# Softmax normalisation of the dilated and MLA heads deferred from the probability rows to the output-projection load, with row sums and output halves passed through DRAM

A Trainium2 kernel in Tile, reviewed for correctness before it was run.

## The reference

~~~python
import math
import jax
import jax.numpy as jnp
from jax import lax
import numpy as np
D_MODEL = 1024
BATCH = 1
SEQ = 1024
DEPTH = 2
ROPE_THETA = 10000.0
NORM_EPS = 1e-6
QBLK = 128
NEG = -1e30
A_HEADS = 6
A_HEAD_DIM = 64
A_CONFIGS = ((128, 1), (512, 4), (2048, 16))
B_HEADS = 6
B_NOPE = 64
B_ROPE = 32
B_V = 64
B_Q_LORA = 384
B_KV_LORA = 128
C_HEADS = 4
C_QK = 32
C_V = 2 * C_QK
C_SUBLN_EPS = 1e-5
A_WIDTH = A_HEADS * A_HEAD_DIM
B_WIDTH = B_HEADS * B_V
C_WIDTH = C_HEADS * C_V
MIX_WIDTH = A_WIDTH + B_WIDTH + C_WIDTH
IN_SPLITS = (A_WIDTH, A_WIDTH, A_WIDTH,
             B_Q_LORA, B_KV_LORA, B_ROPE,
             C_HEADS * 2 * C_QK, C_HEADS * 2 * C_QK, C_WIDTH)
IN_COLS = int(sum(IN_SPLITS))
D_FF = 4 * D_MODEL
kernel_name = "hybrid_dilated_mla_diffattn_block"
def rmsnorm(x, g, eps=NORM_EPS):
    xf = x.astype(jnp.float32)
    y = xf * lax.rsqrt(jnp.mean(xf * xf, axis=-1, keepdims=True) + eps)
    return (y * g.astype(jnp.float32)).astype(x.dtype)
def rope_tables(seq, dim):
    half = dim // 2
    inv = 1.0 / (ROPE_THETA ** (jnp.arange(half, dtype=jnp.float32) / half))
    ang = jnp.arange(seq, dtype=jnp.float32)[:, None] * inv[None, :]
    return jnp.cos(ang), jnp.sin(ang)
def apply_rope(x, cos, sin):
    half = x.shape[-1] // 2
    xf = x.astype(jnp.float32)
    x1, x2 = xf[..., :half], xf[..., half:]
    return jnp.concatenate([x1 * cos - x2 * sin, x1 * sin + x2 * cos], axis=-1).astype(x.dtype)
def to_heads(t, n_heads):
    b, s, _ = t.shape
    return t.reshape(b, s, n_heads, -1).transpose(0, 2, 1, 3)
def from_heads(t):
    b, h, s, d = t.shape
    return t.transpose(0, 2, 1, 3).reshape(b, s, h * d)
def banded_attn(q, k, v, span, scale):
    b, g, n, dh = q.shape
    nb = n // span
    qb = q.reshape(b, g, nb, span, dh)
    kb = k.reshape(b, g, nb, span, dh)
    vb = v.reshape(b, g, nb, span, v.shape[-1])
    def with_prev(t):
        prev = jnp.pad(t[:, :, :-1], ((0, 0), (0, 0), (1, 0), (0, 0), (0, 0)))
        return jnp.concatenate([prev, t], axis=3)
    kk, vv = with_prev(kb), with_prev(vb)
    s = jnp.einsum('bgnqd,bgnkd->bgnqk', qb, kk).astype(jnp.float32) * scale
    qi = jnp.arange(span)[:, None]
    ki = jnp.arange(2 * span)[None, :]
    dist = qi + span - ki
    blk = jnp.arange(nb)[:, None, None]
    valid = (dist >= 0) & (dist <= span) & ((blk > 0) | (ki >= span))
    s = jnp.where(valid, s, NEG)
    lse = jax.nn.logsumexp(s, axis=-1)
    p = jnp.exp(s - lse[..., None])
    out = jnp.einsum('bgnqk,bgnkd->bgnqd', p.astype(v.dtype), vv)
    return out.reshape(b, g, n, -1), lse.reshape(b, g, n)
def dilated_attn(q, k, v, window, dilation, scale):
    b, h, s, dh = q.shape
    span = window // dilation
    unit = dilation * span
    sp = -(-s // unit) * unit
    sub = sp // dilation
    def split(t):
        t = jnp.pad(t, ((0, 0), (0, 0), (0, sp - s), (0, 0)))
        return t.reshape(b, h, sub, dilation, t.shape[-1]).transpose(0, 1, 3, 2, 4).reshape(b, h * dilation, sub, t.shape[-1])
    out, lse = banded_attn(split(q), split(k), split(v), span, scale)
    out = out.reshape(b, h, dilation, sub, -1).transpose(0, 1, 3, 2, 4).reshape(b, h, sp, -1)[:, :, :s]
    lse = lse.reshape(b, h, dilation, sub).transpose(0, 1, 3, 2).reshape(b, h, sp)[:, :, :s]
    return out, lse
def causal_attn(q, k, v, scale, coef):
    b, h, m, s, dq = q.shape
    nb = s // QBLK
    qb = q.reshape(b, h, m, nb, QBLK, dq).transpose(3, 0, 1, 2, 4, 5)
    kpos = jnp.arange(s)
    def one(args):
        qblk, i = args
        sc = jnp.einsum('bhmqd,bhmkd->bhmqk', qblk, k).astype(jnp.float32) * scale
        qpos = i * QBLK + jnp.arange(QBLK)
        sc = jnp.where(kpos[None, :] <= qpos[:, None], sc, NEG)
        p = jnp.einsum('bhmqk,m->bhqk', jax.nn.softmax(sc, axis=-1), coef)
        return jnp.einsum('bhqk,bhkd->bhqd', p.astype(v.dtype), v)
    out = lax.map(one, (qb, jnp.arange(nb)))
    return out.transpose(1, 2, 0, 3, 4).reshape(b, h, s, -1)
def mixer_dilated(qa, ka, va, cos64, sin64):
    q = apply_rope(to_heads(qa, A_HEADS), cos64, sin64)
    k = apply_rope(to_heads(ka, A_HEADS), cos64, sin64)
    v = to_heads(va, A_HEADS)
    scale = A_HEAD_DIM ** -0.5
    outs, lses = [], []
    for window, dilation in A_CONFIGS:
        o, l = dilated_attn(q, k, v, window, dilation, scale)
        outs.append(o)
        lses.append(l)
    w = jax.nn.softmax(jnp.stack(lses, axis=0), axis=0)
    out = jnp.sum(w[..., None].astype(v.dtype) * jnp.stack(outs, axis=0), axis=0)
    return from_heads(out)
def mixer_mla(cq, ckv, kr, q_norm_g, w_uq, kv_norm_g, w_ukv, cos32, sin32):
    b, s, _ = cq.shape
    qf = to_heads(rmsnorm(cq, q_norm_g) @ w_uq, B_HEADS)
    kvf = to_heads(rmsnorm(ckv, kv_norm_g) @ w_ukv, B_HEADS)
    q = jnp.concatenate([qf[..., :B_NOPE], apply_rope(qf[..., B_NOPE:], cos32, sin32)], axis=-1)
    k_rope = jnp.broadcast_to(apply_rope(kr, cos32, sin32)[:, None], (b, B_HEADS, s, B_ROPE))
    k = jnp.concatenate([kvf[..., :B_NOPE], k_rope], axis=-1)
    v = kvf[..., B_NOPE:]
    coef = jnp.ones((1,), jnp.float32)
    out = causal_attn(q[:, :, None], k[:, :, None], v, (B_NOPE + B_ROPE) ** -0.5, coef)
    return from_heads(out)
def mixer_diff(qc, kc, vc, lam_params, subln_g, lam_init, cos32, sin32):
    b, s, _ = qc.shape
    q = apply_rope(qc.reshape(b, s, C_HEADS, 2, C_QK).transpose(0, 2, 3, 1, 4), cos32, sin32)
    k = apply_rope(kc.reshape(b, s, C_HEADS, 2, C_QK).transpose(0, 2, 3, 1, 4), cos32, sin32)
    v = to_heads(vc, C_HEADS)
    lp = lam_params.astype(jnp.float32)
    lam = jnp.exp(jnp.sum(lp[0] * lp[1])) - jnp.exp(jnp.sum(lp[2] * lp[3])) + lam_init
    coef = jnp.stack([jnp.ones((), jnp.float32), -lam])
    out = causal_attn(q, k, v, C_QK ** -0.5, coef)
    out = rmsnorm(out, subln_g, C_SUBLN_EPS) * (1.0 - lam_init)
    return from_heads(out)
def setup_inputs(seed: int = 0) -> dict:
    key = jax.random.key(seed)
    ks = jax.random.split(key, 16)
    def nrm(k, shape, fan):
        return jax.random.normal(k, shape, jnp.float32) * (fan ** -0.5)
    def gain(k, shape):
        return 1.0 + 0.02 * jax.random.normal(k, shape, jnp.float32)
    return {
        "x": jax.random.normal(ks[0], (BATCH, SEQ, D_MODEL), jnp.float32),
        "ln1_g": gain(ks[1], (DEPTH, D_MODEL)),
        "w_in": nrm(ks[2], (DEPTH, D_MODEL, IN_COLS), D_MODEL),
        "mla_q_norm_g": gain(ks[3], (DEPTH, B_Q_LORA)),
        "mla_w_uq": nrm(ks[4], (DEPTH, B_Q_LORA, B_HEADS * (B_NOPE + B_ROPE)), B_Q_LORA),
        "mla_kv_norm_g": gain(ks[5], (DEPTH, B_KV_LORA)),
        "mla_w_ukv": nrm(ks[6], (DEPTH, B_KV_LORA, B_HEADS * (B_NOPE + B_V)), B_KV_LORA),
        "diff_lambda": 0.1 * jax.random.normal(ks[7], (DEPTH, 4, C_QK), jnp.float32),
        "diff_subln_g": gain(ks[8], (DEPTH, C_V)),
        "w_o": nrm(ks[9], (DEPTH, MIX_WIDTH, D_MODEL), MIX_WIDTH),
        "ln2_g": gain(ks[10], (DEPTH, D_MODEL)),
        "w_up": nrm(ks[11], (DEPTH, D_MODEL, D_FF), D_MODEL),
        "w_down": nrm(ks[12], (DEPTH, D_FF, D_MODEL), D_FF),
        "final_g": gain(ks[13], (D_MODEL,)),
    }
def reference(x, ln1_g, w_in, mla_q_norm_g, mla_w_uq, mla_kv_norm_g, mla_w_ukv,
              diff_lambda, diff_subln_g, w_o, ln2_g, w_up, w_down, final_g):
    s = x.shape[1]
    cos64, sin64 = rope_tables(s, A_HEAD_DIM)
    cos32, sin32 = rope_tables(s, C_QK)
    split_idx = [int(v) for v in np.cumsum(IN_SPLITS)[:-1]]
    for layer in range(DEPTH):
        lam_init = 0.8 - 0.6 * math.exp(-0.3 * layer)
        h = rmsnorm(x, ln1_g[layer])
        proj = h @ w_in[layer]
        qa, ka, va, cq, ckv, kr, qc, kc, vc = jnp.split(proj, split_idx, axis=-1)
        out_a = mixer_dilated(qa, ka, va, cos64, sin64)
        out_b = mixer_mla(cq, ckv, kr, mla_q_norm_g[layer], mla_w_uq[layer],
                          mla_kv_norm_g[layer], mla_w_ukv[layer], cos32, sin32)
        out_c = mixer_diff(qc, kc, vc, diff_lambda[layer], diff_subln_g[layer], lam_init, cos32, sin32)
        mixed = jnp.concatenate([out_a, out_b, out_c], axis=-1)
        x = x + mixed @ w_o[layer]
        u = rmsnorm(x, ln2_g[layer]) @ w_up[layer]
        x = x + jnp.square(jax.nn.relu(u)) @ w_down[layer]
    return rmsnorm(x, final_g)
_drawn_inputs = setup_inputs
def setup_inputs(seed=0):
    import zlib
    import numpy as np
    out = dict(_drawn_inputs(seed))
    spreads = {}
    factors = {'ln1_g': 3.273,
     'mla_q_norm_g': 8.0,
     'mla_kv_norm_g': 8.0,
     'diff_subln_g': 5.413,
     'final_g': 2.725}
    for name, (base, spread) in spreads.items():
        noise = np.random.default_rng([zlib.crc32(name.encode()), seed]).standard_normal(out[name].shape)
        drawn = base * np.exp(spread * noise) if base else spread * noise
        out[name] = jnp.asarray(drawn.astype(out[name].dtype))
    for name, factor in factors.items():
        out[name] = (out[name] * factor).astype(out[name].dtype)
    return out
~~~

## The kernel before

This version passed the check below.

Parts that the change does not touch are left out, as marked.

~~~python
import heapq
import math
from contextlib import ExitStack
import numpy as np
import concourse.bass as bass
import concourse.tile as tile
from concourse import mybir
from concourse._compat import with_exitstack
F32 = mybir.dt.float32
F32R = mybir.dt.float32r
I32 = mybir.dt.int32
AF = mybir.ActivationFunctionType
ALU = mybir.AluOpType
AX = mybir.AxisListType
P = 128
S = 1024
D = 1024
NT = 8
DEPTH = 2
DFF = 4096
IN = 2464
QA, KA, VA, CQ, CKV, KR, QC, KC, VC = 0, 384, 768, 1152, 1536, 1664, 1696, 1952, 2208
SC_A = 64 ** -0.5
SC_B = 96 ** -0.5
SC_C = 32 ** -0.5
BIG = 3.0e38
SLOTS = {'ht': (4096, 8), 'hs': (4096, 2), 'qkv': (12288, 2), 'big': (4096, 3), 'mx': (2048, 2), 'w': (2048, 16), 'p2': (2048, 2), 'pw': (4096, 5), 'stk': (4096, 9), 'tmp': (2048, 3), 'pp': (2048, 5), 'oo': (2048, 2), 'ms': (2048, 2)}
BANKS = {'s': 6, 'pt': 3, 'o': 2, 'x': 3, 'c': 6, 'l': 4, 'v': 3, 'f': 5, 'j': 8, 'u': 8, 't': 4, 'd': 8}
RANKS = (0, -10, 0, 0, 100)
LATE = 3700
RU = 'oo'
WB = -140
PG = (0, 3)
CHUNKS = ("A0", "C0", "C1", "A1", "A2")
SHARE = (3.0, 7.5, 7.5, 10.0)
WEIGHT = (0.794, 1.089, 1.186)
SPAN = (0.5, 0.7, 0.2, 0.7, 0.9)
PLAN = ((-1.3, 7), (9.8, 15), (14.3, 22.7), (22.7, 30.5), (31.2, 37.2), (37.5, 38.9), (40, 46.2), (45.5, 54.7), (58, 62.9), (62.3, 66))
LAG = 3
DEEP = 6000.0
WAYS = {'hi': 'g', 'hiact': 's', 'lo': 'vg', 'lop': 'g', 'evac': 'sv', 'norm': 'g', 'osum': 's', 'oadd': 'g', 'lsc': 'gs', 'rope': 'v', 'sq': 's', 'fadd': 'gv', 'fhi': 'sg', 'flo': 'vg', 'fnorm': 'sg', 'fevac': 'sv', 'fsnap': 's', 'fsq': 'sv'}
SHARED = 0.5
BLOCKS = (0, 4, 8, 12, 15)
ORDER = (6, 5, 7, 4, 3, 1, 2)
MIX = {6: 'ht', 0: 'ht', 7: 'ht', 1: 'ht', 2: 'stk', 3: 'stk', 4: 'hs', 5: 'stk'}
AHEAD = 5
LEAD = 2
EARLY = 3
EARLY_AT = 0
XB = -40
NB = (0, 0)
XR = 1
LN = (0, 2, 4)
HT = ('p2', 'mx', 'oo', 'ms')
DT = (('p2', 'mx', 'oo', 'ms'), ('w',) * 4, ('w',) * 4, ('w',) * 4)
TC_ARGS = dict(schedule_with_timeline_sim=True)
ENGINES = {"tensor": "PE", "vector": "DVE", "scalar": "Activation", "gpsimd": "Pool", "sync": "SP"}
HOP = {"gpsimd": 190.0, "scalar": 200.0, "tensor": 200.0, "vector": 210.0, "sync": 200.0}
HOPS = {("gpsimd", "vector"): 70.0, ("scalar", "gpsimd"): 180.0, ("scalar", "tensor"): 280.0, ("scalar", "vector"): 150.0,
        ("vector", "tensor"): 256.0, ("scalar", "scalar"): 153.0, ("vector", "vector"): 90.0, ("gpsimd", "gpsimd"): 90.0,
        ("tensor", "tensor"): 0.0}
def _shape_of(pattern, shape, sizes):
    def parse(side):
        out, cur = [], None
        for w in side.replace("(", " ( ").replace(")", " ) ").split():
            if w == "(":
                cur = []
            elif w == ")":
                out.append(cur)
                cur = None
            elif cur is not None:
                cur.append(w)
            else:
                out.append([w])
        return out
    left, right = [parse(x) for x in pattern.split("->")]
    n = dict(sizes)
    for grp, d in zip(left, shape):
        known = math.prod(n[w] for w in grp if w in n)
# ... lines 80 to 83 left out
class View:
# ... lines 85 to 107 left out
    def unsqueeze(self, d):
        return View(self.base, self.shape[:d] + (1,) + self.shape[d:], self.chain + (("unsqueeze", (d,), {}),), self.box, self.dt)
    def broadcast_to(self, shape):
        return View(self.base, shape, self.chain + (("broadcast_to", (shape,), {}),), self.box, self.dt)
    def real(self):
# ... lines 113 to 116 left out
class Noted:
# ... lines 118 to 120 left out
    def make(self):
        if self.made is None:
            kw = dict(tag=self.tag, bufs=1 if self.psum else self.bufs) if self.tag else {}
            self.made = self.pool.tile(list(self.shape), self.dt, name=self.name, **kw)
# ... lines 125 to 129 left out
class Op:
    def __init__(self, ways, costs, one, deps, after, tiles, fresh, rank):
        self.ways, self.costs, self.one, self.deps, self.after = ways, costs, one, deps, after
        self.tiles, self.fresh, self.rank, self.way = tiles, fresh, rank, None
        self.port = {}
class Recorder:
    def __init__(self, nc):
        self.nc, self.ops, self.bias, self.tags = nc, [], 0, {}
        for e in ENGINES:
            setattr(self, e, Engine(self, e))
    def tile(self, pool, shape, dt, name, tag=None, bufs=1, psum=False):
        return View(Noted(pool, tuple(shape), dt, tag, bufs, name, psum), shape, (), tuple((0, d) for d in shape), dt, list(range(len(shape))))
    def note(self, eng, method, args, kw):
# ... lines 143 to 364 left out
):
    nc = Recorder(tc.nc)
    cp = ctx.enter_context(tc.tile_pool(name="cp", bufs=1))
    pool = ctx.enter_context(tc.tile_pool(name="pool", bufs=1))
    sm = ctx.enter_context(tc.tile_pool(name="sm", bufs=16))
    psum = ctx.enter_context(tc.tile_pool(name="psum", bufs=1, space=bass.MemoryType.PSUM))
    dram = ctx.enter_context(tc.tile_pool(name="dram", bufs=1, space=bass.MemoryType.DRAM))
    def tl(tag, shape, name, dt=F32):
        assert 4 * math.prod(shape[1:]) <= SLOTS[tag][0]
        return nc.tile(pool, shape, dt, name, tag, SLOTS[tag][1])
    def b4(shape, name, dt=F32):
        return tl("big", shape, name, dt)
    def bank(tag, name):
        return nc.tile(psum, [P, 512], F32, name, tag, BANKS[tag], True)
# ... lines 379 to 385 left out
    def st(name, n=16):
        return nc.tile(sm, [P, 16], F32, name, "st", 16)
    def one(shape, name, bufs=2):
        return nc.tile(sm, shape, F32, name, name, bufs)
    LETTER = {"s": "scalar", "v": "vector", "g": "gpsimd"}
    def copy(kind, o, i, scale=None):
        ways = []
        for z in WAYS[kind]:
            if z == "s":
                ways.append(("scalar", "activation", (o, i, AF.Copy), dict(scale=1.0 if scale is None else scale)))
            elif z == "v":
                ways.append(("vector", "tensor_copy", (o, i), {}) if scale is None else ("vector", "tensor_scalar", (o, i, scale, None, ALU.mult), {}))
            else:
                ways.append(("gpsimd", "tensor_scalar", (o, i, 1.0, 0.0, ALU.mult, ALU.add) if scale is None else (o, i, scale, 1.0, ALU.mult, ALU.mult), {}))
        nc.either(*ways)
    def pair(kind, o, a, b, op):
        nc.either(*[(LETTER[z], "tensor_tensor", (), dict(out=o, in0=a, in1=b, op=op)) for z in WAYS[kind]])
    def hi_pool(o, i, scale=None):
        copy("hi", o, i, scale)
    def hi_act(o, i, scale=None):
        copy("hiact", o, i, scale)
    def lo_dve(o, i, h, scale=None):
        if scale is not None:
            nc.vector.scalar_tensor_tensor(o, i, scale, h.bitcast(F32), ALU.mult, ALU.subtract)
        elif i.base.psum:
            nc.vector.tensor_tensor(out=o, in0=i, in1=h.bitcast(F32), op=ALU.subtract)
        else:
            pair("lo", o, i, h.bitcast(F32), ALU.subtract)
    def lo_pool(o, i, h):
        pair("lop", o, i, h.bitcast(F32), ALU.subtract)
    def mm(o, a, b, start, stop):
        nc.tensor.matmul(o, a, b, start=start, stop=stop, skip_group_check=True)
    def mm3(o, ah, al, bh, bl, start, stop):
        mm(o, ah, bh, start, False)
        mm(o, ah, bl, False, False)
        mm(o, al, bh, False, stop)
    def bcast_row(ap, n):
        return ap.rearrange("(o n) -> o n", o=1).broadcast_to([P, n])
    def cols(src, n, name, bufs=2):
        t = one([P, n], name, bufs)
        nc.sync.dma_start(t, src.rearrange("(k p) -> p k", p=P))
        return t
    ident = nc.tile(cp, [P, P], F32, "ident")
    nc.sync.dma_start(ident, c_ident)
    xl_dram = nc.tile(dram, [S, D], F32, "xl_dram")
    x_dram = nc.tile(dram, [S, D], F32, "x_dram")
    hc_dram = nc.tile(dram, [7, 16, P, 512], F32, "hc_dram")
    hp_dram = nc.tile(dram, [2 * (16 - BLOCKS[-1]), P, S], F32, "hp_dram")
    hl_dram = nc.tile(dram, [DEPTH * NT, P, D], F32, "hl_dram")
    cq_dram = nc.tile(dram, [DEPTH * S, 512], F32, "cq_dram")
    mix_dram = nc.tile(dram, [DEPTH * D, S], F32, "mix_dram")
    def rstd_of(y, ssq, n, eps, w, nm):
        v = one([P, 8], "rv")[:, :w]
        nc.vector.tensor_scalar(v, ssq, 1.0 / n, eps, ALU.mult, ALU.add)
        newton(y, v, w)
    def newton(y, v, w):
        h = one([P, 8], "rh")[:, :w]
        a = one([P, 8], "ra")[:, :w]
        ai = a.bitcast(I32)
        nc.vector.tensor_single_scalar(ai, v.bitcast(I32), 1, ALU.logical_shift_right)
        nc.vector.tensor_scalar(y.bitcast(I32), ai, -1, 0x5F3759DF, ALU.mult, ALU.add)
        nc.vector.tensor_scalar(h, v, -0.5, None, ALU.mult)
        for _ in range(3):
            if w == 1:
                nc.vector.scalar_tensor_tensor(a, y, y, h, ALU.mult, ALU.mult)
            else:
                nc.vector.tensor_tensor(out=a, in0=y, in1=y, op=ALU.mult)
                nc.vector.tensor_tensor(out=a, in0=a, in1=h, op=ALU.mult)
            nc.vector.scalar_tensor_tensor(y, a, 1.5, y, ALU.add, ALU.mult)
    def rope(t3, u, cos, s1, s2, h):
        pair("rope", u[..., 0:h], t3[..., h:], s1, ALU.mult)
        pair("rope", u[..., h:], t3[..., 0:h], s2, ALU.mult)
        pair("rope", t3, t3, cos, ALU.mult)
        pair("rope", t3, t3, u, ALU.add)
    def sumsq(acc, src, nm, n=D, kind="sq"):
        junk = tl("pw" if n > 512 else "ms", [P, n], f"jk_{nm}")
        ways = {"s": ("scalar", "activation", (junk, src, AF.Square), dict(accum_out=acc)),
                "v": ("vector", "tensor_tensor_reduce", (), dict(out=junk, in0=src, in1=src, scale=1.0, scalar=0.0, op0=ALU.mult, op1=ALU.add, accum_out=acc))}
        nc.either(*[ways[z] for z in WAYS[kind]])
    def split(src, nm, scale=None, shape=None):
        shape = shape or [P, 512]
        h = tl("w", shape, f"h_{nm}", F32R)
        l = tl("w", shape, f"l_{nm}", F32R)
        raw = tl("p2", shape, f"r_{nm}")
        nc.sync.dma_start(raw, src)
        hi_pool(h, raw, scale)
        lo_dve(l, raw, h, scale)
        return h, l
    xs = gf = None
    for L in range(DEPTH):
        lam_init = 0.8 - 0.6 * math.exp(-0.3 * L)
        r1 = one([P, 8], "r1")
        g1 = cols(ln1_g[L], 8, "g1")
        heads = {}
        krt = one([P, NT, 32], "krt", 1)
        def rope_heads(qkv, t2, tab, nh, hd, nm):
            u = tl(RU, [P, 2, nh, hd], f"ru_{L}_{nm}_{t2}")
            ts_ = slice(2 * t2, 2 * t2 + 2)
            t3 = qkv[:, ts_, 0:2, :].rearrange("p t a (h d) -> p t (a h) d", d=hd)
# ... lines 485 to 605 left out
        mixf = {}
        def mix_tile(f, g):
            if (f, g) not in mixf:
                mixf[f, g] = tl("mx", [P, 512], f"mix_{L}_{f}_{g}")
            return mixf[f, g]
        def mix_out(f, g, src, r0=0, n=P):
            nc.sync.dma_start(mix_dram[L * D + f * P + r0:L * D + f * P + r0 + n, g * 512:(g + 1) * 512], src)
        lath, latl = [], []
# ... lines 614 to 640 left out
        def turned(nm, fill_, done):
            box = {}
            def elem(q):
                box[q] = tl("tmp", [P, 4, P], f"tm_{nm}_{q}", F32R)
                fill_(box[q], slice(4 * q, 4 * q + 4))
            def turn_(q):
                pt = bank("x", f"pt_{nm}_{q}")
                for j in range(4):
                    nc.tensor.transpose(pt[:, j * P:(j + 1) * P], box[q][:, j, :].bitcast(F32), ident)
                done(slice(q * 512, (q + 1) * 512), pt)
            return [[(0, lambda q=q: elem(q)), (428, lambda q=q: turn_(q))] for q in range(2)]
        def zipped(*pairs):
            e = [x for p in pairs for x in [p[0]]]
# ... lines 654 to 658 left out
            return out
        def make_v(vsrc, par, nm):
            v = tl("stk", [P, NT, P], f"vhl_{nm}", F32R)
            vh = v[:, :, 64 * par:64 * par + 64]
            vl = v[:, :, 64 - 64 * par:128 - 64 * par]
            hi_pool(vh, vsrc)
            lo_pool(vl, vsrc, vh)
            return v, 64 * par, 64 - 64 * par
        def scores(hd, g):
            maps, scale, nm = hd["maps"], hd["scale"], hd["nm"]
            hd["P"][g] = [None, None]
            cur = {}
            def piece(i, mi, z, c0, m):
                W = (i + 1) * P
                passes, coef = maps[mi]
                if c0 == 0:
                    cur["w"] = st(f"w_{nm}_{i}_{mi}")
                    cur["p"] = tl("pw", [P, W], f"p_{nm}_{i}_{mi}")
                w, p = cur["w"], cur["p"]
                s = bank("s", f"s_{nm}_{i}_{mi}_{c0}")
                n = max(256, m)
                for pi, (lq, rk) in enumerate(passes):
                    mm(s[:, 0:n], lq[:, i * P:(i + 1) * P], rk[:, c0:c0 + n], pi == 0, pi == len(passes) - 1)
                nc.vector.tensor_tensor_reduce(out=p[:, c0:c0 + m], in0=s[:, 0:m], in1=hd["mask"](W, c0, m), scale=-scale,
                                               scalar=w[:, 0:1] if z else BIG, op0=ALU.add, op1=ALU.min, accum_out=w[:, z:z + 1])
                if c0 + m < W:
                    return
                tot = hd["tot"][mi][:, i] if "tot" in hd else w[:, 2:3]
                nc.scalar.activation(p, p, AF.Exp, bias=w[:, z:z + 1], scale=-1.0, accum_out=tot)
                if mi == 0:
                    if coef is None:
                        nc.vector.reciprocal(w[:, 3:4], tot)
                        copy("norm", p, p, w[:, 3:4])
                    hd["P"][g][i % 2] = p
                else:
                    prev = hd["P"][g][i % 2]
                    nc.vector.reciprocal(w[:, 3:4], tot)
                    nc.vector.scalar_tensor_tensor(w[:, 4:5], w[:, 3:4], hd["tot"][0][:, i], coef, ALU.mult, ALU.mult)
                    nc.vector.scalar_tensor_tensor(prev, p, w[:, 4:5], prev, ALU.mult, ALU.add)
            bl = []
            for i in (2 * g, 2 * g + 1):
                for mi in range(len(maps)):
                    W = (i + 1) * P
                    cuts = [0, W] if W <= 512 else [0, hd.get("cut", 384), W] if W == 640 else [0, 512, W]
                    for z in range(len(cuts) - 1):
                        c0, m = cuts[z], cuts[z + 1] - cuts[z]
                        bl.append((len(maps[mi][0]) * max(256, m) * 0.42, lambda i=i, mi=mi, z=z, c0=c0, m=m: piece(i, mi, z, c0, m)))
            return bl
        def values(hd, g):
            (v, oh, ol), nm = hd["v"], hd["nm"]
            b0 = g % 2 * 256
            parts = {}
            def turn_(jp):
                if g % 2 == 0 and jp == 0:
                    hd["o"] = bank("o", f"o_{nm}_{g}")
                n = 512 if jp < g else 384
                pt = bank("pt", f"ptp_{nm}_{g}_{jp}")
                for c in range(n // P):
                    qi, j = (c % 2, 2 * jp + c // 2) if c < 2 or jp < g else (1, 2 * jp + 1)
                    nc.tensor.transpose(pt[:, c * P:(c + 1) * P], hd["P"][g][qi][:, j * P:(j + 1) * P], ident)
                ph = tl("pp", [P, 512], f"ph_{nm}_{g}_{jp}", F32R)
                pl = tl("pp", [P, 512], f"pl_{nm}_{g}_{jp}", F32R)
                hi_act(ph[:, :n], pt[:, :n])
                lo_dve(pl[:, :n], pt[:, :n], ph[:, :n])
                parts[jp] = ph, pl
            def product(jp):
                o = hd["o"]
                ph, pl = parts[jp]
                for c in range(2):
                    j = 2 * jp + c
                    if c == 0 or jp < g:
                        cs = slice(c * 256, c * 256 + 256)
                        mm(o[:, b0:b0 + 256], v[:, j, :], ph[:, cs], g % 2 == 0 and j == 0, False)
                        mm(o[:, b0:b0 + 256], v[:, j, :], pl[:, cs], False, False)
                    else:
                        cs, os_ = slice(256, 384), slice(b0 + 128, b0 + 256)
                        mm(o[0:64, os_], v[:, j, oh:oh + 64], ph[:, cs], False, False)
                        mm(o[0:64, os_], v[:, j, oh:oh + 64], pl[:, cs], False, False)
                        mm(o[0:64, os_], v[:, j, ol:ol + 64], ph[:, cs], False, g % 2 == 1)
                if g % 2 == 1 and jp == g:
                    hd["fin"](g // 2, o)
            bl = [(428, lambda: turn_(0))]
            for jp in range(g + 1):
                if jp < g:
                    bl.append((428, lambda jp=jp: turn_(jp + 1)))
                bl.append((436 if jp < g else 380, lambda jp=jp: product(jp)))
            return bl
        def o_sum(g, o, f, par, nm):
            tmp = tl("oo", [P, 512], f"ot_{nm}_{g}")
            rows = slice(64 * par, 64 * par + 64)
            dst = tl("oo", [P, 512], f"od_{nm}_{g}")[rows, :] if f < 6 else mix_tile(f, g)[rows, :]
            copy("osum", tmp[rows, :], o[64:128, :])
            copy("osum", dst, o[0:64, :])
            pair("oadd", dst, dst, tmp[rows, :], ALU.add)
            if f < 6:
                mix_out(f, g, dst, 64 * par, 64)
        def fin_mix(f, par, nm):
            return lambda g, o: o_sum(g, o, f, par, nm)
        def mask_a(W, c0, m):
            return maska[:, S - W + c0:S - W + c0 + m]
        def mask_c(W, c0, m):
            if c0 + m == W:
                return maskc[:, 512 - m:512]
            return maskc[:, 0:1].broadcast_to([P, m])
        def prep_a(h):
            i, par = h // 2, h % 2
            qa, ka, va = heads[f"A{i}"]
            nm = f"A{L}{h}"
            c = slice(64 * par, 64 * par + 64)
            qs = tl("stk", [P, S], f"qs_{nm}", F32R)
            k1s = tl("stk", [P, S], f"k1s_{nm}", F32R)
            k2s = tl("stk", [P, S], f"k2s_{nm}", F32R)
            def two(src):
                def f(o, ts_):
                    hi_pool(o[:, :, 0:64], src[:, ts_, c])
                    lo_dve(o[:, :, 64:128], src[:, ts_, c], o[:, :, 0:64])
                return f
            def keys(cs, pt):
                hi_act(k1s[:, cs], pt)
                for z in range(2):
                    nc.sync.dma_start(k2s[64 * z:64 * z + 64, cs].bitcast(F32), k1s[64 - 64 * z:128 - 64 * z, cs].bitcast(F32))
            k = turned(f"k{nm}", two(ka), keys)
            q = turned(f"q{nm}", two(qa), lambda cs, pt: hi_act(qs[:, cs], pt))
            bl = zipped(k[0], k[1], q[0], q[1])
            return bl, dict(maps=[([(qs, k1s), (qs, k2s)], None)], mask=mask_a, scale=SC_A, nm=nm, P={},
                            v=make_v(va[:, :, c], par, nm), fin=fin_mix(i, par, nm))
        bx = {}
        def shared_b():
            def load():
                gq = cols(q_norm_g[L], 3, "gq")
                gk = cols(kv_norm_g[L], 1, "gk")
                raw = b4([P, 768], f"wkr_{L}")
                nc.sync.dma_start(raw, w_ukv[L])
                wk = [tl("hs", [P, 2, 6, 64], f"wk{z}_{L}", F32R) for z in "hl"]
                src = raw.rearrange("p (h s d) -> p s h d", h=6, s=2)
                for z in range(2):
                    hi_pool(wk[0][:, z], src[:, z], gk)
                    lo_dve(wk[1][:, z], src[:, z], wk[0][:, z], gk)
                wq = [b4([P, 3, 192], f"wqr{z}_{L}", F32R) for z in "hl"]
                for k in range(3):
                    rr = tl("ms", [P, 6, 32], f"wqrr_{L}_{k}")
                    nc.sync.dma_start(rr, w_uq[L, k * P:(k + 1) * P, :].rearrange("p (h d) -> p h d", h=6)[:, :, 64:96])
                    rr = rr.rearrange("p h d -> p (h d)")
                    hi_pool(wq[0][:, k], rr, gq[:, k:k + 1])
                    lo_dve(wq[1][:, k], rr, wq[0][:, k], gq[:, k:k + 1])
                bx.update(gq=gq, wk=wk, wq=wq)
                bx["R"] = tl("qkv", [P, 3, S], f"rot_{L}", F32R)
                bx["V"] = tl("qkv", [P, NT, 384], f"v_{L}")
                u = tl("oo", [P, NT, 32], f"rkr_{L}")
                rope(krt, u, ropeb[:, 0], ropeb[:, 1, :, 0:16], ropeb[:, 1, :, 16:32], 16)
                ks = tl("ms", [P, NT, 2, 32], f"ks_{L}", F32R)
                hi_pool(ks[:, :, 0], krt)
                lo_dve(ks[:, :, 1], krt, ks[:, :, 0])
                bx["ks"] = ks
                bx["KR"] = [tl("mx", [P, 512], f"kr_{L}_{z}", F32R) for z in range(2)]
            def key(z):
                pt = bank("l", f"ptkr_{L}_{z}")
                for j in range(4):
                    nc.tensor.transpose(pt[:64, j * P:(j + 1) * P], bx["ks"][:, 4 * z + j].rearrange("p a b -> p (a b)").bitcast(F32), ident)
                hi_act(bx["KR"][z][:64, :], pt[:64, :])
            def query(tp):
                ps = bank("l", f"pqr_{L}_{tp}")
                for j in range(2):
                    for k in range(3):
                        mm3(ps[:, j * 192:(j + 1) * 192], lath[tp][:, j, k], latl[tp][:, j, k], bx["wq"][0][:, k], bx["wq"][1][:, k], k == 0 and j == 0, k == 2)
                q = tl("tmp", [P, 2, 6, 32], f"qr_{L}_{tp}")
                copy("evac", q.rearrange("p t h d -> p (t h d)"), ps[:, 0:384])
                u = tl(RU, [P, 2, 6, 32], f"rqr_{L}_{tp}")
                bc = lambda w, a, b: ropeb[:, w, 2 * tp:2 * tp + 2, a:b].unsqueeze(2).broadcast_to([P, 2, 6, b - a])
                rope(q, u, bc(0, 0, 32), bc(1, 0, 16), bc(1, 16, 32), 16)
                for j in range(2):
                    t = 2 * tp + j
# ... lines 831 to 847 left out
        def pair_b(i):
            nm = f"B{L}{i}"
            box = {}
            def load():
# ... lines 852 to 856 left out
                for k in range(3):
                    src = raw[:, k].rearrange("p a b -> p (a b)")
                    hi_pool(box["w"][0][:, k], src, bx["gq"][:, k:k + 1])
                    lo_dve(box["w"][1][:, k], src, box["w"][0][:, k], bx["gq"][:, k:k + 1])
                q = [[tl("stk", [P, S], f"q{z}{j}_{nm}", F32R) for z in "hl"] for j in range(2)]
                k = [[[tl("w", [P, 512], f"k{z}{j}{y}_{nm}", F32R) for y in range(2)] for z in "hl"] for j in range(2)]
# ... lines 863 to 870 left out
            def keys(y):
                ps = bank("l", f"pkn_{nm}_{y}")
                for x in range(2):
                    w = [z[:, 0, 2 * i:2 * i + 2].rearrange("p h d -> p (h d)") for z in bx["wk"]]
                    tp = 2 * y + x
                    mm3(ps[:, x * 256:(x + 1) * 256], w[0], w[1], lath[tp][:, :, 3], latl[tp][:, :, 3], x == 0, True)
                (h, l), (h1, l1) = [[z[y] for z in kk] for kk in pairs[i][1]]
                hi_act(h, ps)
                lo_dve(l, ps, h)
                spread_out(h, l, h1, l1, lambda z, j: bx["KR"][y][32 * z:32 * z + 32, :])
            def queries(y):
                ps = bank("l", f"pqn_{nm}_{y}")
                for x in range(2):
                    tp = 2 * y + x
                    for k in range(3):
                        mm3(ps[:, x * 256:(x + 1) * 256], box["w"][0][:, k], box["w"][1][:, k], lath[tp][:, :, k], latl[tp][:, :, k], x == 0 and k == 0, k == 2)
                cs = slice(y * 512, (y + 1) * 512)
                (h, l), (h1, l1) = [[z[:, cs] for z in qq] for qq in pairs[i][0]]
                hi_act(h, ps)
                lo_dve(l, ps, h)
                spread_out(h, l, h1, l1, lambda z, j: bx["R"][64 * z + 32 * j:64 * z + 32 * j + 32, i, cs])
            return [(0, load)] + [(c, lambda f=f, y=y: f(y)) for y in range(2) for c, f in ((650, keys), (1950, queries))]
        class Halves:
            def __init__(self, a, b):
                self.t = a, b
            def __getitem__(self, ix):
                z = ix[1].start // 512
                return self.t[z][:96, ix[1].start - 512 * z:ix[1].stop - 512 * z]
        def prep_b(h):
            i, j = h // 2, h % 2
            nm = f"B{L}{h}"
            qh, ql = [z[:96] for z in pairs[i][0][j]]
            kh, kl = [Halves(*z) for z in pairs[i][1][j]]
            return [], dict(maps=[([(qh, kh), (qh, kl), (ql, kh)], None)], mask=mask_c, scale=SC_B, nm=nm, P={}, cut=512,
                            v=make_v(bx["V"][:, :, 64 * h:64 * h + 64], j, nm), fin=fin_mix(3 + i, j, nm))
        cst = {}
        def prep_c0():
            dl = st(f"dl_{L}")
            dlt = one([P, 4, 32], "dlt", 1)
            nc.sync.dma_start(dlt.rearrange("p a b -> p (a b)"), bcast_row(diff_lambda[L].rearrange("a b -> (a b)"), 128))
            dlp = one([P, 2, 32], "dlp", 1)
            for j in range(2):
                nc.vector.tensor_tensor(out=dlp[:, j, :], in0=dlt[:, 2 * j, :], in1=dlt[:, 2 * j + 1, :], op=ALU.mult)
            nc.vector.tensor_reduce(out=dl[:, 0:2], in_=dlp, axis=AX.X, op=ALU.add)
            nc.scalar.activation(dl[:, 2:4], dl[:, 0:2], AF.Exp)
            nc.vector.tensor_tensor(out=dl[:, 4:5], in0=dl[:, 3:4], in1=dl[:, 2:3], op=ALU.subtract)
            nlam = one([P, 1], "nlam")
            nc.vector.tensor_scalar(nlam, dl[:, 4:5], -lam_init, None, ALU.add)
            sg = one([P, 1], "sg")
            for j in range(2):
                nc.sync.dma_start(sg[64 * j:64 * j + 64, :], subln_g[L].rearrange("(p o) -> p o", o=1))
            sg2 = one([P, 1], "sg2")
            nc.vector.tensor_scalar(sg2, sg, 1.0 - lam_init, None, ALU.mult)
            cst["nlam"], cst["sg2"] = nlam, sg2
        def prep_c(h):
            i, par = h // 2, h % 2
            qc, kc, vc = heads[f"C{i}"]
            nm = f"C{L}{h}"
            if h == 0:
                prep_c0()
            if par == 0:
                cst[i] = one([P, NT, 2, 2], "tot")
            tot = cst[i]
            sts_ = {w: [tl("stk", [P, S], f"{w}s_{nm}{m}", F32R) for m in range(2)] for w in "qk"}
            maps = [([(sts_["q"][m], sts_["k"][m])], cst["nlam"]) for m in range(2)]
            c = slice(64 * par, 64 * par + 64)
            def two(src):
                def f(o, ts_):
                    o4 = o.rearrange("p t (m z d) -> p t m z d", m=2, z=2)
                    s4 = src[:, ts_, c].rearrange("p t (m d) -> p t m d", m=2)
                    for m in range(2):
                        hi_pool(o4[:, :, m, 0], s4[:, :, m])
                        lo_pool(o4[:, :, m, 1], s4[:, :, m], o4[:, :, m, 0])
                return f
            def rows(w):
                m0, m1 = sts_[w]
                def f(cs, pt):
# ... lines 948 to 962 left out
            bl = zipped(k[0], k[1], q[0], q[1])
            def fin(g, o):
                o_sum(g, o, 6 + i, par, nm)
                if par == 0:
                    return
                of = mix_tile(6 + i, g)
                r = one([P, 16], "cr")
                box = []
                def norm():
                    pt = bank("c", f"ct_{nm}_{g}")
                    for t in range(4):
                        nc.tensor.transpose(pt[:, t * P:(t + 1) * P], of[:, t * P:(t + 1) * P], ident)
                    sq = tl("ms", [P, 8, 64], f"csq_{nm}_{g}")
                    nc.scalar.activation(sq.rearrange("p a b -> p (a b)"), pt, AF.Square)
                    nc.vector.tensor_reduce(out=r[:, 0:8], in_=sq, axis=AX.X, op=ALU.add)
                    ri = one([P, 8], "ci")
                    nc.vector.reciprocal(ri.rearrange("p (a b) -> p a b", b=2), tot[:, 4 * g:4 * g + 4, 0, :])
                    nc.vector.tensor_tensor(out=r[:, 0:8], in0=r[:, 0:8], in1=ri, op=ALU.mult)
                    nc.vector.tensor_tensor(out=r[:, 0:8], in0=r[:, 0:8], in1=ri, op=ALU.mult)
                    rstd_of(r[:, 8:16], r[:, 0:8], 64, 1e-5, 8, f"c{nm}{g}")
                    nc.vector.tensor_tensor(out=r[:, 8:16], in0=r[:, 8:16], in1=ri, op=ALU.mult)
                    nc.vector.tensor_tensor(out=sq, in0=pt.rearrange("p (a b) -> p a b", b=64),
                                            in1=r[:, 8:16].unsqueeze(2).broadcast_to([P, 8, 64]), op=ALU.mult)
                    box.append(sq)
                def back():
                    sq = box[0]
                    pb = bank("c", f"cb_{nm}_{g}")
                    for t in range(4):
                        nc.tensor.transpose(pb[:, t * P:(t + 1) * P], sq[:, 2 * t:2 * t + 2, :].rearrange("p a b -> p (a b)"), ident)
                    hi_act(of, pb)
                    mix_out(6 + i, g, of)
                later.extend([(SPAN[3], norm), (SPAN[4], back)])
            return bl, dict(P={}, tot=[tot[:, :, m, par:par + 1] for m in range(2)], maps=maps, mask=mask_c, scale=SC_C, nm=nm, v=make_v(vc[:, :, 64 * par:64 * par + 64], par, nm), fin=fin)
        xs = [None] * NT
        groups = [(6, 0), (7, 1), (2, 3, 4), (5,)]
        def project_load(gi):
            ws, mx = [], []
            if gi == 0:
                for t in range(NT):
                    xs[t] = x_tile(t, f"xr_{L}_{t}")
                    src = x[0] if L == 0 else xl_dram
                    nc.sync.dma_start(xs[t], src[t * P:(t + 1) * P, :])
            for f in groups[gi]:
                sc = cst["sg2"] if f >= 6 else None
                ws.append([split(w_o[L, f * P:(f + 1) * P, z * 512:(z + 1) * 512], f"wo_{L}_{f}_{z}", sc) for z in range(2)])
                tag = MIX[f]
                mh = tl(tag, [P, S], f"mixh_{L}_{f}", F32R)
                ml = tl(tag, [P, S], f"mixl_{L}_{f}", F32R)
                for z in range(2):
                    cs = slice(z * 512, (z + 1) * 512)
                    raw = tl("pp", [P, 512], f"mixr_{L}_{f}_{z}")
                    nc.sync.dma_start(raw, mix_dram[L * D + f * P:L * D + (f + 1) * P, cs])
                    hi_pool(mh[:, cs], raw)
                    lo_dve(ml[:, cs], raw, mh[:, cs])
                mx.append((mh, ml))
            return ws, mx
        def project_mm(o, t, c, ws, mx, start, stop):
            ts_ = slice(t * P, (t + 1) * P)
            for fi in range(len(mx)):
                mm3(o, mx[fi][0][:, ts_], mx[fi][1][:, ts_], ws[fi][c][0], ws[fi][c][1], start and fi == 0, stop and fi == len(mx) - 1)
        def project_add(o, t, c):
            cs = slice(c * 512, (c + 1) * 512)
            nc.vector.tensor_tensor(out=xs[t][:, cs], in0=o, in1=xs[t][:, cs], op=ALU.add)
        def project(gi):
            box = []
            def part(t, c):
                o = bank("f", f"po_{L}_{gi}_{t}_{c}")
                project_mm(o, t, c, *box[0], True, True)
                project_add(o, t, c)
            return [(0, lambda: box.append(project_load(gi)))] + [(1296, lambda t=t, c=c: part(t, c)) for t in range(NT) for c in range(2)]
        units = [(prep_a if ci[0] == "A" else prep_c, 2 * int(ci[1]) + j) for ci in CHUNKS for j in range(2)]
        units += [(prep_b, h) for h in range(6)]
# ... lines 1035 to 1042 left out
        def spread(main, extra):
            keyed = []
            for z, (bl, k0, k1) in enumerate(main + extra):
                tot, at = sum(c for c, _ in bl) or 1, 0
                for c, f in bl:
                    keyed.append((k0 + (k1 - k0) * (at + c / 2) / tot, len(keyed), f, min(z, 3)))
                    at += c
            for k, f in later:
                keyed.append((k, len(keyed), f, 4))
            later.clear()
            for _, _, f, kind in sorted(keyed, key=lambda x: x[:2]):
                nc.bias = RANKS[kind]
                f()
# ... lines 1056 to 1118 left out
        XTAG = {1: "ht", 2: "ht", 3: "stk", 5: "stk"}
# ... lines 1120 to 1150 left out
        UT, JUNK = ("hs", "hs", "big", "pw", "pw"), 2
# ... lines 1152 to 1290 left out
        PAT = ("ht",) * 8 + ("pw",) * 5
# ... lines 1292 to 1304 left out
        TT = ("stk", "stk", "stk", "hs")
# ... lines 1306 to 1407 left out
_INS = ["x", "ln1_g", "w_in", "mla_q_norm_g", "mla_w_uq", "mla_kv_norm_g", "mla_w_ukv", "diff_lambda",
        "diff_subln_g", "w_o", "ln2_g", "w_up", "w_down", "final_g"]
_OUTS = [((1, S, D), "float32")]
# ... lines 1411 to 1428 left out
def kernel(**inputs):
# ... lines 1430 to 1438 left out
    for name, a in given:
        arrays[f"in_{name}_dram"] = a
        args.append(nc.dram_tensor(f"in_{name}_dram", a.shape, _mybir.dt.from_np(a.dtype), kind="ExternalInput").ap())
    for i, (shape, dtype) in enumerate(_OUTS):
        dt = _mybir.dt.from_np(_np.dtype(dtype))
        args.append(nc.dram_tensor(f"out_{i}_dram", shape, dt, kind="ExternalOutput").ap())
# ... lines 1445 to 1450 left out
~~~

## The change

Dividing every probability row by its sum costs a full-width pass per query block. This version leaves the exponentials of the A and B heads unnormalised and keeps the eight row sums of a head in one small tile. Those sums are transposed four at a time, inverted and stored in `rs_dram`. The two halves of each head's output go to `half_dram` as they leave PSUM. When the projection loads a feature block, it adds the halves and multiplies by the broadcast reciprocals, so the scaling touches 64 output rows per head.

~~~diff
--- before.py
+++ after.py
@@ -37,9 +37,9 @@
 SPAN = (0.5, 0.7, 0.2, 0.7, 0.9)
 PLAN = ((-1.3, 7), (9.8, 15), (14.3, 22.7), (22.7, 30.5), (31.2, 37.2), (37.5, 38.9), (40, 46.2), (45.5, 54.7), (58, 62.9), (62.3, 66))
 LAG = 3
 DEEP = 6000.0
-WAYS = {'hi': 'g', 'hiact': 's', 'lo': 'vg', 'lop': 'g', 'evac': 'sv', 'norm': 'g', 'osum': 's', 'oadd': 'g', 'lsc': 'gs', 'rope': 'v', 'sq': 's', 'fadd': 'gv', 'fhi': 'sg', 'flo': 'vg', 'fnorm': 'sg', 'fevac': 'sv', 'fsnap': 's', 'fsq': 'sv'}
+WAYS = {'hi': 'g', 'hiact': 's', 'lo': 'vg', 'lop': 'g', 'evac': 'sv', 'onorm': 'vg', 'osum': 's', 'oadd': 'g', 'lsc': 'gs', 'rope': 'v', 'sq': 's', 'fadd': 'gv', 'fhi': 'sg', 'flo': 'vg', 'fnorm': 'sg', 'fevac': 'sv', 'fsnap': 's', 'fsq': 'sv'}
 SHARED = 0.5
 BLOCKS = (0, 4, 8, 12, 15)
 ORDER = (6, 5, 7, 4, 3, 1, 2)
 MIX = {6: 'ht', 0: 'ht', 7: 'ht', 1: 'ht', 2: 'stk', 3: 'stk', 4: 'hs', 5: 'stk'}
@@ -433,8 +433,10 @@
     hp_dram = nc.tile(dram, [2 * (16 - BLOCKS[-1]), P, S], F32, "hp_dram")
     hl_dram = nc.tile(dram, [DEPTH * NT, P, D], F32, "hl_dram")
     cq_dram = nc.tile(dram, [DEPTH * S, 512], F32, "cq_dram")
     mix_dram = nc.tile(dram, [DEPTH * D, S], F32, "mix_dram")
+    half_dram = nc.tile(dram, [2, DEPTH * 6 * P, S], F32, "half_dram")
+    rs_dram = nc.tile(dram, [DEPTH * 12, S], F32, "rs_dram")
     def rstd_of(y, ssq, n, eps, w, nm):
         v = one([P, 8], "rv")[:, :w]
         nc.vector.tensor_scalar(v, ssq, 1.0 / n, eps, ALU.mult, ALU.add)
         newton(y, v, w)
@@ -682,15 +684,19 @@
                 nc.vector.tensor_tensor_reduce(out=p[:, c0:c0 + m], in0=s[:, 0:m], in1=hd["mask"](W, c0, m), scale=-scale,
                                                scalar=w[:, 0:1] if z else BIG, op0=ALU.add, op1=ALU.min, accum_out=w[:, z:z + 1])
                 if c0 + m < W:
                     return
-                tot = hd["tot"][mi][:, i] if "tot" in hd else w[:, 2:3]
+                tot = hd["tot"][mi][i] if coef is None else hd["tot"][mi][:, i]
                 nc.scalar.activation(p, p, AF.Exp, bias=w[:, z:z + 1], scale=-1.0, accum_out=tot)
                 if mi == 0:
-                    if coef is None:
-                        nc.vector.reciprocal(w[:, 3:4], tot)
-                        copy("norm", p, p, w[:, 3:4])
                     hd["P"][g][i % 2] = p
+                    if coef is None and i % 4 == 3:
+                        z = i // 4
+                        pt = bank("c", f"pts_{nm}_{z}")
+                        nc.tensor.transpose(pt[:4, 0:P], hd["sums"][:, 4 * z:4 * z + 4], ident)
+                        r = tl("oo", [4, P], f"rs_{nm}_{z}")
+                        nc.vector.reciprocal(r, pt[:4, 0:P])
+                        nc.sync.dma_start(rs_dram[hd["row"], z * 512:z * 512 + 512].rearrange("(t p) -> t p", p=P), r)
                 else:
                     prev = hd["P"][g][i % 2]
                     nc.vector.reciprocal(w[:, 3:4], tot)
                     nc.vector.scalar_tensor_tensor(w[:, 4:5], w[:, 3:4], hd["tot"][0][:, i], coef, ALU.mult, ALU.mult)
@@ -745,16 +751,23 @@
             return bl
         def o_sum(g, o, f, par, nm):
             tmp = tl("oo", [P, 512], f"ot_{nm}_{g}")
             rows = slice(64 * par, 64 * par + 64)
-            dst = tl("oo", [P, 512], f"od_{nm}_{g}")[rows, :] if f < 6 else mix_tile(f, g)[rows, :]
+            dst = mix_tile(f, g)[rows, :]
             copy("osum", tmp[rows, :], o[64:128, :])
             copy("osum", dst, o[0:64, :])
             pair("oadd", dst, dst, tmp[rows, :], ALU.add)
-            if f < 6:
-                mix_out(f, g, dst, 64 * par, 64)
         def fin_mix(f, par, nm):
-            return lambda g, o: o_sum(g, o, f, par, nm)
+            def fin(g, o):
+                tmp = tl("oo", [P, 512], f"ot_{nm}_{g}")
+                copy("osum", tmp, o)
+                for z in range(2):
+                    r = (L * 6 + f) * P + 64 * par
+                    nc.sync.dma_start(half_dram[z, r:r + 64, g * 512:(g + 1) * 512], tmp[64 * z:64 * z + 64, :])
+            return fin
+        def summed(h, f):
+            t = one([P, NT], "sums")
+            return dict(sums=t, tot=[[t[:, i:i + 1] for i in range(NT)]], row=(L * 6 + f) * 2 + h % 2)
         def mask_a(W, c0, m):
             return maska[:, S - W + c0:S - W + c0 + m]
         def mask_c(W, c0, m):
             if c0 + m == W:
@@ -780,9 +793,9 @@
             k = turned(f"k{nm}", two(ka), keys)
             q = turned(f"q{nm}", two(qa), lambda cs, pt: hi_act(qs[:, cs], pt))
             bl = zipped(k[0], k[1], q[0], q[1])
             return bl, dict(maps=[([(qs, k1s), (qs, k2s)], None)], mask=mask_a, scale=SC_A, nm=nm, P={},
-                            v=make_v(va[:, :, c], par, nm), fin=fin_mix(i, par, nm))
+                            v=make_v(va[:, :, c], par, nm), fin=fin_mix(i, par, nm), **summed(h, i))
         bx = {}
         def shared_b():
             def load():
                 gq = cols(q_norm_g[L], 3, "gq")
@@ -901,9 +914,9 @@
             nm = f"B{L}{h}"
             qh, ql = [z[:96] for z in pairs[i][0][j]]
             kh, kl = [Halves(*z) for z in pairs[i][1][j]]
             return [], dict(maps=[([(qh, kh), (qh, kl), (ql, kh)], None)], mask=mask_c, scale=SC_B, nm=nm, P={}, cut=512,
-                            v=make_v(bx["V"][:, :, 64 * h:64 * h + 64], j, nm), fin=fin_mix(3 + i, j, nm))
+                            v=make_v(bx["V"][:, :, 64 * h:64 * h + 64], j, nm), fin=fin_mix(3 + i, j, nm), **summed(h, 3 + i))
         cst = {}
         def prep_c0():
             dl = st(f"dl_{L}")
             dlt = one([P, 4, 32], "dlt", 1)
@@ -1009,10 +1022,21 @@
                 mh = tl(tag, [P, S], f"mixh_{L}_{f}", F32R)
                 ml = tl(tag, [P, S], f"mixl_{L}_{f}", F32R)
                 for z in range(2):
                     cs = slice(z * 512, (z + 1) * 512)
-                    raw = tl("pp", [P, 512], f"mixr_{L}_{f}_{z}")
-                    nc.sync.dma_start(raw, mix_dram[L * D + f * P:L * D + (f + 1) * P, cs])
+                    raw = tl("ms", [P, 512], f"mixr_{L}_{f}_{z}")
+                    if f < 6:
+                        r = slice((L * 6 + f) * P, (L * 6 + f + 1) * P)
+                        nc.sync.dma_start(raw, half_dram[0, r, cs])
+                        other, rs = tl("mx", [P, 512], f"mixo_{L}_{f}_{z}"), tl("pp", [P, 512], f"mixs_{L}_{f}_{z}")
+                        nc.sync.dma_start(other, half_dram[1, r, cs])
+                        for j in range(2):
+                            src = rs_dram[(L * 6 + f) * 2 + j:(L * 6 + f) * 2 + j + 1, cs]
+                            nc.sync.dma_start(rs[64 * j:64 * j + 64, :], src.broadcast_to([64, 512]))
+                        pair("onorm", raw, raw, other, ALU.add)
+                        pair("onorm", raw, raw, rs, ALU.mult)
+                    else:
+                        nc.sync.dma_start(raw, mix_dram[L * D + f * P:L * D + (f + 1) * P, cs])
                     hi_pool(mh[:, cs], raw)
                     lo_dve(ml[:, cs], raw, mh[:, cs])
                 mx.append((mh, ml))
             return ws, mx
~~~

## The check

The check is the build for the chip, then a run in the instruction-level simulator with its race detector on. The run must end, and the outputs must be finite and agree with the reference within bounds. The ways it can end:

A. it passes
B. a data race: two accesses to the same memory (SBUF, PSUM or DRAM) that nothing orders, a PSUM bank conflict among them
C. a semaphore race: a wait that different increments can meet, or an increment or clear that is not ordered with a wait and can change what the wait sees
D. deadlock or hang: instructions wait on each other for ever, whether the build finds the cycle, the simulator stops, or the run times out
E. NaN or inf turns up in an output or on the way
F. wrong values: finite, but they differ from the reference by more than the check allows
G. a read of memory that was never written or still holds another tile's data, or an access out of bounds
H. the build refuses the kernel: no space, an operand or instruction that the hardware rules do not allow, or a check of the builder such as low-precision accumulation
I. the chip stops the program with an error

## The review, before the run

**Row sums.** `summed` makes one `[P, NT]` tile per head, and each `i` writes its own column through `accum_out=tot`. The transpose runs when `i % 4 == 3` and reads `hd["sums"][:, 4 * z:4 * z + 4]`. Those columns belong to blocks 4z to 4z+3, all recorded earlier. `z` is reassigned only after its use in `bias=w[:, z:z+1]`. C heads have a `coef`, so they keep `[:, i]` indexing and skip the branch. The tag has two buffers. Heads score one after another, so at most two sums tiles should be live.

**Transpose and reciprocal.** A [128,4] input with `ident` gives [4,128] in its own "c" bank. `key` already transposes a [128,64] input the same way. VectorE reads PSUM and writes a [4,128] tile, which is 512 bytes in a 2048-byte `oo` slot. Each row's largest exponential is about 1, so no sum is zero.

**`rs_dram` layout.** Element [t, p] goes to column `z*512 + t*128 + p`, which is the query number. The row is `(L*6+f)*2 + h%2`, at most 23 of 24. The read takes row `(L*6+f)*2 + j` into partitions 64j to 64j+63. `h % 2` equals `par`, so heads and rows agree. `bcast_row` already uses a zero-stride DRAM source.

**`half_dram` layout.** Rows start at `(L * 6 + f) * P + 64 * par`, at most 1472, and 64 rows end at 1536, the extent. `o` is fully written: the `c == 0` products cover all 128 rows of each 256-column half. For odd `par` the high and low halves swap places. The diagonal tail adds both terms into `o[0:64]`. The sum of the halves is correct in both cases.

**Ordering.** Both DRAM buffers are pool tiles, tracked like `mix_dram`. The sums are stored during scores, before `fin`. `fin` runs where `mix_out` ran, and the loads stay where they were. Layers use disjoint rows.

**Slots.** `raw` moves to `ms`, `other` takes `mx`, and `rs` takes `pp`. Each is created and consumed inside one `z` iteration.
- The place that deserves the least trust is `mx`, with two slots. `bx["KR"]` holds both from `shared_b` until `keys` of the last `pair_b`. An `other` recorded in between might never get a slot.
- `project` costs 1296 per part, which is two blocks × 3 passes × 512 columns, so it fits groups 0 and 1. Ten `PLAN` entries match four chunk projections, `shared_b`, three `pair_b` and two `project`. That places the last `pair_b` at 45.5–54.7 and the first projection load at 58. The code that pairs them is not shown, so this is inference.
- `mix_tile` for f = 6 and 7 also uses `mx`. Its last use is in `back`, before `KR` is written.
- `oo` now holds one tile in `fin_mix` instead of two.

**Space.** `SLOTS` sums to 200704 bytes per partition. The SBUF page of the Trainium skill gives about 208 KiB usable, which leaves 12288 for `cp` and `sm`. The change adds about 64 bytes there. A kernel packed to the last bytes would fail, but that is unlikely.

**Names.** `'norm'` leaves `WAYS`. The only shown use is removed, and the feed-forward has `'fnorm'`. A hidden `copy("norm", ...)` would raise a KeyError at build.

**Numerics.** Exponentials lie in [0, 1]. The high/low split keeps the same relative error, and scaling after the product is linear. `(raw + other) * rs` is then split for the projection as before.

**Engines.** `onorm` runs on VectorE or GpSimd with SBUF operands only, all starting at partition 0. PSUM is read only by ScalarE and VectorE.

Chances: A 86%, B 1%, C 1%, D 4%, E 1%, F 2%, G 2%, H 3%, I 0%.

Forecast: A.

## The result

The version passed the check. It also gave the right result on a Trainium2 chip.

## Why

The pass on both the simulator and the chip is the evidence. Below is what keeps each risky place right. No run with a part left out is shown, so every slip named here is not run.

**Moving the division.** The output of a query is linear in its probability row. Dividing 64 output rows by the row sums at the load therefore equals, up to rounding, dividing the whole row before the product. `tensor_tensor_reduce` chains its minimum from column 0 to column `z` of `w`, so `bias=w[:, z:z+1]` is the minimum over the whole row. The exponentials stay at or below 1, and the largest is about 1, so the reciprocal is finite. C heads subtract two maps that must be on one scale; they leave map 0 unnormalised and scale map 1 by the ratio of the two sums, and the condition on `coef` keeps them on that old path.

**Reading four sums at once.** The transpose runs at `i % 4 == 3` and reads columns `4 * z` to `4 * z + 3`. With `z = i // 4` these are blocks 0–3, then 4–7, all written by earlier `accum_out=tot`. A trigger at `i % 4 == 1` would have read two columns not yet written.

**Addresses in `rs_dram`.** The store puts element (t, p) at `z*512 + t*128 + p`, which is the query number. The writer uses `(L * 6 + f) * 2 + h % 2` and the reader uses `... * 2 + j` for partitions `64 * j` onward. These agree because `par` is `h % 2`. Exchanging the two rows would scale each head by its neighbour's sums and give finite, wrong values.

**Copying the whole bank.** `copy("osum", tmp, o)` reads all 128 rows and 512 columns. Block j = 0 is always a `c == 0` product and covers 128 rows of its 256 columns, for even and odd `g`. The one start matmul clears the bank's bits, so the second half's first product overwrites. The diagonal tail adds all three of its products into `o[0:64]` only, which is harmless because the load adds the two halves. Storing only one half would have lost part of the product.

**DRAM order.** `half_dram` and `rs_dram` are pool tiles, so Tile tracks writes against later reads. `half_dram` is written in `fin`, where `mix_out` stood. The sums are stored in `scores`, before `fin` of the same blocks. A load recorded before its store would have come ahead of the write it needs.

**Slots.** `sums` gets its slot at its first write, in block 0 of a head's scores, and is last read at block 7, so two buffers suffice for heads scored in turn. `mx` has two slots, as `ms` and `oo` do, but a long-lived holder: `other` needs one of the two, and `bx["KR"]` fills both until `keys` of the last `pair_b`. Sixteen heads of four groups make 64 steps. `PLAN` ends at 66 and reads naturally in those steps, with the last `pair_b` ending at 54.7 and the first projection starting at 58. Had an `other` been recorded inside that life, its load would have waited for a slot whose release depends on later code.

**What is not settled.** The pairing of `PLAN` entries with work, and the tile-release code, stand in lines left out. The pass shows that the slots suffice but not by what margin. The size of the numerical error and any change in speed are not shown.

## On a chip

A simulator pass leaves open what state PSUM holds from an earlier kernel and how DMA timing varies; here the version also gave the right result on a Trainium2 chip. The PSUM page of the Trainium skill says that the written-bits persist from kernel to kernel, and the code answers this with a start matmul in each output bank (`g % 2 == 0 and j == 0`). One right chip result does not show how the kernel behaves over many runs.

## The review in hindsight

The forecast was right. The steps that decided it were the address checks with numbers: row 23 of 24, extent 1536, and column `z*512 + t*128 + p`. The coverage argument for `o` decided as much: the `c == 0` products reach all 128 rows, so copying the whole bank reads nothing unwritten.

The review also put its doubt in a sensible place. It named the two `mx` slots, gave the holder `bx["KR"]`, and used the `PLAN` intervals 45.5–54.7 and 58 to separate them, marking this as inference.

One real flaw is small. It states "Its last use is in `back`, before `KR` is written" as a fact, although the order of `back` and `shared_b` depends on the same hidden scheduling code. The line needed the same mark as the `KR` argument. Counting four groups per head places the C heads at steps 8 to 24, well ahead of 31.2, where the same reading of `PLAN` starts `shared_b`, and would have supported it.

## What to carry to other kernels

When a normalisation is moved past a matmul, check that everything between is linear, that the unnormalised values stay bounded, and that paths which need normalised values are kept apart. When results pass through DRAM, write out the address formula of writer and reader with the largest index, and check that each store is recorded before its load. When a load takes new tags, list the tiles that already hold each tag's slots and how long they live; the tag with the fewest free slots comes first.
